# A change to a kernel

A Trainium2 kernel in Tile. Each change is traced through the code before it is run; then its result is given, and at the end why.

## The inputs

From the reference program:

~~~python
D_MODEL = 1024
BATCH = 1
SEQ = 1024
DEPTH = 1
PLE_DIM = 256
NORM_EPS = 1e-6
SSD_HEADS = 8
SSD_HEAD_DIM = 64
SSD_WIDTH = SSD_HEADS * SSD_HEAD_DIM
SSD_GROUPS = 2
SSD_STATE = 128
SSD_CONV = 4
SSD_CHUNK = 128
SSD_CONV_CH = SSD_WIDTH + 2 * SSD_GROUPS * SSD_STATE
DIFF_HEADS = 4
DIFF_QK_DIM = 32
DIFF_V_DIM = 2 * DIFF_QK_DIM
DIFF_QK_WIDTH = DIFF_HEADS * 2 * DIFF_QK_DIM
DIFF_WIDTH = DIFF_HEADS * DIFF_V_DIM
Q_BLOCK = 128
REL_BUCKETS = 32
REL_MAX_DIST = 128
MLSTM_HEADS = 4
MLSTM_HEAD_DIM = 64
MLSTM_WIDTH = MLSTM_HEADS * MLSTM_HEAD_DIM
MLSTM_CHUNK = 128
MIX_WIDTH = SSD_WIDTH + DIFF_WIDTH + MLSTM_WIDTH
FFN_HIDDEN = 256 * (-(-(8 * D_MODEL) // (3 * 256)))
IN_SPLITS = (SSD_WIDTH, SSD_CONV_CH, SSD_HEADS,
             DIFF_QK_WIDTH, DIFF_QK_WIDTH, DIFF_WIDTH,
             MLSTM_WIDTH, MLSTM_WIDTH, MLSTM_WIDTH, MLSTM_WIDTH, MLSTM_HEADS, MLSTM_HEADS)
IN_COLS = sum(IN_SPLITS)
kernel_name = "hybrid_ssd_diffattn_mlstm_trunk"
~~~

The reference program's inputs, by name, type and shape:

~~~text
x: float32 [1, 1024, 1024]
p: float32 [1, 1, 1024, 256]
norm1_w: float32 [1, 1024]
w_in: float32 [1, 1024, 3344]
ssd_conv_w: float32 [1, 4, 1024]
ssd_conv_b: float32 [1, 1024]
ssd_dt_bias: float32 [1, 8]
ssd_a_log: float32 [1, 8]
ssd_d: float32 [1, 8]
ssd_norm_w: float32 [1, 512]
diff_lq1: float32 [1, 32]
diff_lk1: float32 [1, 32]
diff_lq2: float32 [1, 32]
diff_lk2: float32 [1, 32]
diff_norm_w: float32 [1, 64]
rel_bias: float32 [32, 4]
mlstm_i_bias: float32 [1, 4]
mlstm_f_bias: float32 [1, 4]
mlstm_norm_w: float32 [1, 256]
w_out: float32 [1, 1024, 1024]
norm2_w: float32 [1, 1024]
w_ffn_gate: float32 [1, 1024, 2816]
w_ffn_up: float32 [1, 1024, 2816]
w_ffn_down: float32 [1, 2816, 1024]
ple_gate_w: float32 [1, 1024, 1024]
ple_proj_w: float32 [1, 256, 1024]
final_norm_w: float32 [1024]
~~~

## The kernel

This version passes the check below. Parts that the changes do not touch are left out, as marked.

~~~python
import math
from contextlib import ExitStack, contextmanager
import numpy as np
import concourse.bass as bass
import concourse.tile as tile
from concourse import mybir
from concourse.masks import make_identity
from concourse._compat import with_exitstack
F32 = mybir.dt.float32
F32R = mybir.dt.float32r
AF = mybir.ActivationFunctionType
ALU = mybir.AluOpType
AX = mybir.AxisListType
PSUM = bass.MemoryType.PSUM
DRAM = bass.MemoryType.DRAM
P = 128
S = 1024
D = 1024
NT = S // P
KT = D // P
H2 = 512
EPS = 1e-6
FF = 2816
NF = FF // P
FGROUPS = [2] * 11
C_Z, C_XBC, C_DT, C_DQ, C_DK, C_DV = 0, 512, 1536, 1544, 1800, 2056
C_MQ, C_MK, C_MV, C_MO, C_MI = 2312, 2568, 2824, 3080, 3336
SMALL = 99
def layout(i):
# ... lines 30 to 38 left out
    tiles = [w[:, c:c + P] for c in c0]
# ... lines 40 to 42 left out
    gu = np.stack([np.asarray(i["w_ffn_gate"])[0], np.asarray(i["w_ffn_up"])[0]])
# ... lines 44 to 47 left out
    def col(v, n):
        return np.asarray(v).reshape(n, P).T
    def row(v):
        return np.broadcast_to(np.asarray(v).reshape(1, -1), (P, np.asarray(v).size))
    cwt = np.asarray(i["ssd_conv_w"])[0].reshape(4, 8, P).transpose(2, 1, 0).reshape(P, 32)
    dsk = np.asarray(i["ssd_d"])[0].reshape(4, 2).T
    o["small"] = np.concatenate([
        cwt, col(i["ssd_conv_b"], 8), col(i["ssd_norm_w"], 4), col(i["mlstm_norm_w"], 2),
        np.tile(np.asarray(i["diff_norm_w"])[0], 2)[:, None], np.repeat(dsk, 64, axis=0),
# ... lines 57 to 68 left out
class InOrder:
    def __init__(self, tc, pe):
        self.tc, self.pe, self.last = tc, pe, None
    def _behind(self, ins):
        if self.last is not None:
            self.tc.add_manual_dep(ins.ins, self.last.name, mybir.DependencyInfo(
                mybir.DependencyClass.NoSync, mybir.DependencyReason.DATA), reason="program order")
        self.last = ins.ins
        return ins
    def matmul(self, *args, **kw):
        return self._behind(self.pe.matmul(*args, **kw))
    def transpose(self, *args, **kw):
        return self._behind(self.pe.transpose(*args, **kw))
@with_exitstack
def trunk(ctx: ExitStack, tc: tile.TileContext, a, out):
# ... lines 84 to 86 left out
    const = ctx.enter_context(tc.tile_pool(name="const", bufs=1))
    raw = ctx.enter_context(tc.tile_pool(name="raw", bufs=1))
    stream = ctx.enter_context(tc.tile_pool(name="stream", bufs=2))
    gp = ctx.enter_context(tc.tile_pool(name="gp", bufs=4))
    ymp = ctx.enter_context(tc.tile_pool(name="ymp", bufs=2))
    dram = ctx.enter_context(tc.tile_pool(name="dram", bufs=1, space=DRAM))
    def right(name, bufs=1):
        return tc.alloc_tile_pool(name=name, bufs=bufs, side="right", reuse_waits="tile")
    def left(name, bufs=1):
        return tc.alloc_tile_pool(name=name, bufs=bufs, side="left", reuse_waits="tile")
    def psum(name, bufs):
        return tc.alloc_tile_pool(name=name, bufs=bufs, space=PSUM, reuse_waits="tile")
    ident = const.tile([P, P], F32, name="ident")
    make_identity(nc, ident)
    ones = const.tile([P, P], F32, name="ones")
    pool.memset(ones, 1.0)
    tri = const.tile([P, P], F32, name="tri")
    pool.affine_select(tri, ones, pattern=[[1, P]], compare_op=ALU.is_ge, fill=0.0, base=0, channel_multiplier=-1)
    mhalf = const.tile([P, 16], F32, name="mhalf")
    pool.memset(mhalf, -0.5)
    def split(src, hi, lo, eng):
        act.copy(hi, src)
        eng.tensor_tensor(lo, src, hi.bitcast(F32), ALU.subtract)
    def load_split(src, hi, lo, eng, pl=None, bufs=1):
        r_ = (pl or raw).tile([P] + list(hi.shape)[1:], F32, tag="raw", name="raw", bufs=bufs)
        sync.dma_start(r_, src)
        split(r_, hi, lo, eng)
    def mm3_steps(ps, pairs):
        n = len(pairs)
        for i, (lh, ll, rh, rl) in enumerate(pairs):
            pe.matmul(ps, lh, rh, start=(i == 0), stop=False)
            pe.matmul(ps, lh, rl, start=False, stop=False)
            pe.matmul(ps, ll, rh, start=False, stop=(i == n - 1))
            yield
    def mm3(ps, pairs):
        for _ in mm3_steps(ps, pairs):
            pass
    up = left("up", 4)
    def parts(half, name):
        return [[up.tile([P, 4, H2], F32R, tag="AB"[half], name=f"{name}{half}{i}{j}") for j in range(2)]
                for i in range(2)]
    uT = [parts(half, "uT") for half in range(2)]
    def uh(half, k):
        return uT[half][0][k // 4][:, k % 4, :]
    def ul(half, k):
        return uT[half][1][k // 4][:, k % 4, :]
    pj = psum("pj", 2)
    zp = right("zp", 1)
    p1pre = right("p1pre", 1)
    dv = p1pre.tile([P, NT, 256], F32, name="dv")
    p0 = right("p0", 1)
    arena = ymp.tile([P, 4 * H2], F32, tag="ym", name="arena")
    used = [0]
    def carve(parts_, *shape):
        n = math.prod(shape)
        v = arena[0:parts_, used[0]:used[0] + n]
        used[0] += n
        return v if len(shape) == 1 else v.rearrange(
            "p (a b) -> p a b", b=shape[1]) if len(shape) == 2 else v.rearrange(
            "p (a b c) -> p a b c", b=shape[1], c=shape[2])
    gt = carve(P, NT, 16)
    ps0 = psum("ps0", 2)
    GW = 272
    wdvh = p0.tile([P, KT, GW], F32R, name="wdvh")
    wdvl = p0.tile([P, KT, GW], F32R, name="wdvl")
    sm = const.tile([P, SMALL], F32, name="sm")
    lq = p0.tile([P, P], F32, name="lq")
    buckets = p0.tile([32, 388], F32, name="buckets")
# ... lines 155 to 164 left out
    n2w = sm[:, 75:83]
    n1w = sm[:, 83:91]
    fnw = sm[:, 91:99]
    def rstd(ps, n, width, pl, eps=None):
        ms = pl.tile([P, width], F32, tag=f"ms{width}", name="ms", bufs=1)
        if eps is None:
            dve.tensor_scalar(ms, ps, 1.0 / n, EPS, ALU.mult, ALU.add)
        else:
            dve.scalar_tensor_tensor(ms, ps, 1.0 / n, eps, ALU.mult, ALU.add)
        rs = pl.tile([P, width], F32, tag=f"rs{width}", name="rs", bufs=1)
        pool.tensor_tensor(rs, ms, mhalf[:, :width], ALU.pow)
        return rs
    def token_rstd(sq, ps, n, pl):
        nt = sq.shape[-1] // P
        for t in range(nt):
            pe.matmul(ps[:, t:t + 1], sq[:, t * P:(t + 1) * P], ones[:, 0:1], start=True, stop=True)
        return rstd(ps[:, 0:nt], n, nt, pl)
    def spread(rs, pb):
        for t in range(rs.shape[-1]):
            pe.transpose(pb[:, t * P:(t + 1) * P], rs[:, t:t + 1].to_broadcast([P, P]), ident)
    @contextmanager
    def late(n):
        tc.cur_priority += n
        yield
        tc.cur_priority -= n
    def w_tile():
        return stream.tile([P, 2, KT, P], F32R, tag="st8", name="w")
    def split_w(src, w):
        for k in range(0, KT, 2):
            split(src[:, k:k + 2], w[:, 0, k:k + 2], w[:, 1, k:k + 2], pool)
    def load_w(src):
        w = w_tile()
        r_ = raw.tile([P, KT, P], F32, tag="raw", name="raw")
        sync.dma_start(r_, src)
        split_w(r_, w)
        return w
    KS = ((5, 6), (4, 5))
    XQ = 4
    xt = [[gp.tile([P, 4, H2], F32, tag="g8", name="xt") for _ in range(2)] for _ in range(2)]
    def x_tokens(t0, n):
        half, c = t0 // H2, slice(t0 % H2, t0 % H2 + n)
        return [xt[half][k // 4][:, k % 4, c] for k in range(KT)]
    def load_x(t0, n):
        half, m = t0 // H2, H2 // n
        for k in range(0, KT, m):
            sync.dma_start(xt[half][k // 4][:, k % 4:k % 4 + m, t0 % H2:t0 % H2 + n],
                           x[k * P:(k + m) * P, t0:t0 + n].rearrange("(i p) s -> p i s", p=P))
    def x_squares(t0, n):
        v = x_tokens(t0, n)
        ssq = p0.tile([P, n], F32, tag="ssq", name="ssq", bufs=2)
        act.activation(ssq, v[0], AF.Square)
        for k in range(1, KT):
            sq = p0.tile([P, n], F32, tag="sq", name="sq", bufs=4)
            act.activation(sq, v[k], AF.Square)
            dve.tensor_tensor(ssq, ssq, sq, ALU.add)
        return token_rstd(ssq, ps0.tile([P, 4], F32, tag="st", name="st", bufs=1), D, p0)
    def norm1(t0, n, rs):
        half, c = t0 // H2, slice(t0 % H2, t0 % H2 + n)
        pb = ps0.tile([P, n], F32, tag="rb", name="rb", bufs=1)
        spread(rs, pb)
        for k, v in enumerate(x_tokens(t0, n)):
            un = p0.tile([P, n], F32, tag="un", name="un", bufs=3)
            dve.scalar_tensor_tensor(un, v, n1w[:, k:k + 1], pb, ALU.mult, ALU.mult)
            split(un, uh(half, k)[:, c], ul(half, k)[:, c], dve)
    warm = p0.tile([P, 1], F32, name="warm")
# ... lines 230 to 232 left out
    wqk = ymp.tile([P, 2, KT, P], F32, tag="ym", name="wqk")
    wdv = []
    for kk in range(0, KT, 2):
# ... lines 236 to 238 left out
        w_ = p0.tile([P, 2, GW], F32, tag="wdv", name="wdv", bufs=4)
# ... lines 240 to 244 left out
    skew = dram.tile([4, P * 384], F32, name="skew")
    rows = dram.tile([4, 384], F32, name="rows")
    def bias_rows():
        pb = pj.tile([4, 384], F32, tag="pj", name="pb")
        pe.matmul(pb, rb, oh, start=True, stop=True)
        bs = p0.tile([4, 384], F32, name="bs")
        act.copy(bs, pb)
        sync.dma_start(rows, bs)
        sync.dma_start(skew.rearrange("h (p u) -> p h u", u=384), rows[None].to_broadcast([P, 4, 384]))
# ... lines 254 to 262 left out
    q_d = [dram.tile([P, 4, S], F32, name=f"q_d{i}") for i in range(2)]
    k_d = [dram.tile([P, 4, S], F32, name=f"k_d{i}") for i in range(2)]
    def qk_evac(dst, parts_, scale):
        def evac(ps, half):
            c = slice(half * H2, (half + 1) * H2)
            t_ = gp.tile([P, 4, H2], F32, tag="g8", name="qk")
            act.activation(t_[:, 0, :], ps, AF.Copy, scale=scale)
            dve.tensor_copy(t_[:, 1, :].bitcast(F32R), t_[:, 0, :])
            dve.tensor_tensor(t_[:, 2, :], t_[:, 0, :], t_[:, 1, :], ALU.subtract)
            for r, part in enumerate(parts_):
                sync.dma_start(dst[r * 32:(r + 1) * 32, :, c].rearrange("d m s -> (d m) s"), t_[:, 1 + part, :])
        return evac
    def q_evac(hp):
        return qk_evac(q_d[hp], (0, 0, 1, 1), -(32.0 ** -0.5))
    def k_evac(hp):
        return qk_evac(k_d[hp], (0, 1, 0, 1), 1.0)
    def proj_pairs(w, half):
        return [(w[:, 0, k, :], w[:, 1, k, :], uh(half, k), ul(half, k)) for k in range(KT)]
    def dv_steps(half, t, name):
        c = slice(t * P, (t + 1) * P)
        ps = ps0.tile([P, GW], F32, tag="pd", name=name, bufs=4)
        return ps, mm3_steps(ps, [(uh(half, k)[:, c], ul(half, k)[:, c], wdvh[:, k, :], wdvl[:, k, :])
                                  for k in range(KT)])
    def dv_evac(half, t, ps):
        act.copy(dv[:, 4 * half + t, :], ps[:, 0:256])
        dve.tensor_copy(gt[:, 4 * half + t, :], ps[:, 256:272])
    pq, pk = (pj.tile([P, H2], F32, tag="pj", name=n) for n in ("pq", "pk"))
    pds = []
    for t0 in (0, 256):
# ... lines 292 to 295 left out
            ps, st = dv_steps(0, t, "pd")
# ... lines 297 to 310 left out
    pq, pk = (pj.tile([P, H2], F32, tag="pj", name=n) for n in ("pq", "pk"))
    for _ in zip(mm3_steps(pq, proj_pairs(wq, 1)), mm3_steps(pk, proj_pairs(wk, 1))):
# ... lines 313 to 316 left out
        ps, st = dv_steps(1, t, "pd")
        for _ in st:
# ... lines 319 to 325 left out
    SCB = 3
    psa = psum("psa", 2)
    def projections():
        n, w = 0, None
        while True:
# ... lines 331 to 333 left out
            else:
                w = w or load_w(a["w_tiles"][i])
                nxt = None
                for half in range(2):
                    ps = pj.tile([P, H2], F32, tag="pj", name="pj")
# ... lines 339 to 349 left out
    def next_w(n):
        for i, _ in jobs[n + 1:]:
            if i is not None:
                return load_w(a["w_tiles"][i])
        return None
# ... lines 355 to 357 left out
    def fill(us):
        owed[0] += us
        while owed[0] > 0 and done[0] < len(jobs):
            step()
    def step():
        if not running:
            running.append(projections())
        owed[0] -= next(running[0])
    def finish(n):
        while done[0] < n:
            step()
        owed[0] = 0.0
        if rest[0]:
            rest[0]()
            rest[0] = None
    G = (4.0, 2.5, 3.0, 3.0, 2.5)
    nacs = const.tile([P, NT, 8], F32, name="nacs")
    dtv = const.tile([P, NT, 8], F32, name="dtv")
    dst = const.tile([P, NT, 8], F32, name="dst")
    cdec = const.tile([P, NT, 8], F32, name="cdec")
    rg = const.tile([P, NT, 4], F32, name="rg")
    es = const.tile([P, NT, 4], F32, name="es")
    em = const.tile([P, NT, 4], F32, name="em")
    nlam = const.tile([P, 1], F32, name="nlam")
    acs_d = dram.tile([64, P], F32, name="acs_d")
    nmx_d = dram.tile([32, P], F32, name="nmx_d")
    wi_d = dram.tile([32, P], F32, name="wi_d")
# ... lines 385 to 407 left out
    pcs = psa.tile([P, 2, NT, 12], F32, tag="pt", bufs=6 - SCB, name="pcs")
# ... lines 409 to 411 left out
    cs = carve(P, 2, NT, 12)
# ... lines 413 to 421 left out
    ptr = psa.tile([P, 2, P], F32, tag="pt", bufs=6 - SCB, name="ptr")
# ... lines 423 to 432 left out
    psm = psa.tile([P, 4, 64], F32, tag="pt", bufs=6 - SCB, name="psm")
# ... lines 434 to 469 left out
    LATE = 600
    AHEAD = 3
    AW = 5
    L1, L2, L3 = 200, 0, -100
    R, F = (34, 42), (2.5, 0.8, 8.0)
    SF, ME, MF = (1.9, 1.9), 0.6, (2.2, 2.2, 2.2)
    bcg, xg = [], []
    def conv_job(i, dst_, j, d):
        prev = [None]
        def evac(ps, half):
            st = p1.tile([P, 3 + H2], F32, tag="cst", name="cst", bufs=2)
# ... lines 481 to 486 left out
            if not dst_:
                dst_.extend(gp.tile([P, 4, H2], F32, tag="g8", name="conv") for _ in range(2))
# ... lines 489 to 494 left out
    ym = [ymp.tile([P, 4, H2], F32, tag="ym", name=f"ym{i}") for i in range(2)]
    last_exp = [None]
    asum = const.tile([P, 2, 16], F32, name="asum")
    def attention(hp):
        tb = p1.tile([P, 1280], F32, tag="tb", name="tb", bufs=2)
        pool.memset(tb[:, 256:1024], 0.0)
        for hl, o in ((0, 1024), (1, 0)):
# ... lines 502 to 506 left out
        def load_keys(i):
            ks[i] = p1.tile([P, 4, H2], F32R, tag="ks", name="ks", bufs=2)
            pool.dma_start(ks[i], k_d[hp][:, :, i * H2:(i + 1) * H2])
        for qb in (range(NT - 1, -1, -1) if hp == 0 else range(NT)):
# ... lines 511 to 514 left out
            q_ = p1.tile([P, 4, P], F32R, tag="qs", name="qs", bufs=2)
            pool.dma_start(q_, q_d[hp][:, :, qb * P:(qb + 1) * P])
            def col(hl, b, qb=qb):
                return b if hl == 0 or qb == 0 else (b - (qb - 1)) % (qb + 1)
            def runs(hl):
                o = []
                for b in range(qb + 1):
                    if o and col(hl, b) == o[-1][2] + o[-1][1] and col(hl, b) % 4 and b % 4:
                        o[-1][1] += 1
                    else:
                        o.append([b, 1, col(hl, b)])
                return o
# ... lines 527 to 529 left out
    def head(hp, qb, hl, q_, ks, tb, col, runs, pv):
# ... lines 531 to 533 left out
        nm = p1.tile([P, 4], F32, tag="nm", name="nm", bufs=6)
        rs0 = asum[:, qb // 4, 4 * (qb % 4) + 2 * hp + hl:4 * (qb % 4) + 2 * hp + hl + 1]
        rs = p1.tile([P, 1], F32, tag="rs", name="rs", bufs=6)
        t_ = tb[:, 1280 - kl:1280] if hl == 0 else tb[:, 0:kl] if qb else tb[:, P:2 * P]
        for m in range(2):
            hm = 2 * hl + m
            if qb >= 4:
                em_ = p1.tile([P, S], F32, tag=f"e{m}", name="e", bufs=3 - m)
            elif m == 0:
                em_ = p1.tile([P, S], F32, tag=f"e{hl}", name="e", bufs=3 - hl)
# ... lines 544 to 546 left out
            for c0 in range(0, qb + 1, 4):
                ps = psa.tile([P, H2], F32, tag="sc", name="sc", bufs=SCB)
# ... lines 549 to 562 left out
        with late(L2):
            rr_ = p1.tile([P, 1], F32, tag="rr", name="rr", bufs=6)
# ... lines 565 to 568 left out
        for b0 in range(0, qb + 1, 4):
            n = min(4, qb + 1 - b0)
            tp = psa.tile([P, 4, P], F32, tag="pt", bufs=6 - SCB, name="tp")
# ... lines 572 to 574 left out
            t_ = zp.tile([P, 4, P], F32, tag="t2", name="aT", bufs=3)
# ... lines 576 to 578 left out
            if hl == 0 and b0 == 0:
                pv[0] = psa.tile([P, P], F32, tag="pt", bufs=6 - SCB, name="pv")
# ... lines 581 to 588 left out
        order = [(hp, qb) for hp in range(2) for qb in (range(NT - 1, -1, -1) if hp == 0 else range(NT))
                 for _ in range(2)]
        rate = [R[hp] / (4 * sum(qb + AW for qb in range(NT))) for hp in range(2)]
        src = (head_ for hp in range(2) for head_ in attention(hp))
# ... lines 593 to 623 left out
    mq = [p2.tile([P, 2, H2], F32, name=f"mq{i}") for i in range(2)]
    mk = [p2.tile([P, 2, H2], F32, name=f"mk{i}") for i in range(2)]
    v1 = p2.tile([P, NT, 4, 65], F32, name="v1")
    pool.memset(v1[:, :, :, 64:65], 1.0)
    def mx(shape, name):
        return psx.tile([P] + shape, F32, tag="mx", name=name)
    p2a = right("p2a", 1)
    def copy_job(i, dst_, j, scale):
        def evac(ps, half):
            act.activation(dst_[half][:, j, :], ps, AF.Copy, scale=scale)
        return i, evac
    def v_job(i, j):
        def evac(ps, half):
            st = zp.tile([P, H2], F32, tag="t2", name="vst", bufs=3)
            act.copy(st, ps)
            def by_token():
                tp = mx([4, P], "vtp")
                for b in range(4):
                    pe.transpose(tp[:, b, :], st[:, b * P:(b + 1) * P], ident)
                dve.tensor_copy(v1[:, 4 * half:4 * half + 4, 2 * j:2 * j + 2, 0:64],
                                tp.rearrange("p b (h e) -> p b h e", h=2))
            return by_token
        return i, evac
    state = [None, None]
    cst = [p2.tile([P, 4, 65], F32, name=f"cst{i}") for i in range(2)]
    for i in range(2):
        pool.memset(cst[i], 0.0)
    def ssd_chunk(c, g):
        half, cc = c // 4, slice((c % 4) * P, (c % 4 + 1) * P)
# ... lines 653 to 656 left out
        ar = p2a.tile([P, 4, P], F32, tag="ar", name="ar", bufs=3)
        sync.dma_start(ar, acs_d[c * 8 + 4 * g:c * 8 + 4 * g + 4, :].rearrange("(o h) l -> o h l", o=1)
                       .to_broadcast([P, 4, P]))
        dm = p2a.tile([P, 4, P], F32, tag="dm", name="dm", bufs=3)
# ... lines 661 to 665 left out
        cbm = p2a.tile([P, P], F32, tag="cbm", name="cbm", bufs=2)
# ... lines 667 to 671 left out
        xdt = p2a.tile([P, 4, 64], F32, tag="xdt", name="xdt", bufs=3)
# ... lines 673 to 676 left out
        if c < NT - 1:
            pb_ = mx([P], "pb_")
            pe.transpose(pb_, bT, ident)
            bn = p2a.tile([P, P], F32, tag="bn", name="bn", bufs=2)
            act.copy(bn, pb_)
            xds = p2a.tile([P, 4, 64], F32, tag="xds", name="xds", bufs=2)
            dve.tensor_tensor(xds, xdt, dst[:, c, hs, None].to_broadcast([P, 4, 64]), ALU.mult)
        yield
        py = mx([2, P], "py")
# ... lines 686 to 693 left out
        if c < NT - 1:
            pst = mx([4, 64], "pst")
            pe.matmul(pst, bn, xds, start=True, stop=True)
            new = p2a.tile([P, 4, 64], F32, tag="prev", name="prev", bufs=4)
# ... lines 698 to 707 left out
        yield
    def pipeline(units, lag, fills):
        units = list(units)
        n = len(units)
        for u in range(n + lag * (len(fills) - 1)):
            for i, us in enumerate(fills):
                if 0 <= u - lag * i < n:
                    next(units[u - lag * i])
                    fill(us)
    def mlstm_chunk(c):
        half, cc = c // 4, slice((c % 4) * P, (c % 4 + 1) * P)
        qT = mq[half][:, :, cc]
        kT = mk[half][:, :, cc]
        w = p2.tile([P, 4, P], F32, tag="w", name="w", bufs=2)
# ... lines 722 to 724 left out
        wi = p2.tile([P, 2, P], F32, tag="wi", name="wi", bufs=2)
# ... lines 726 to 740 left out
        if c > 0:
            qw = p2.tile([P, 2, P], F32, tag="qw", name="qw", bufs=2)
            pool.tensor_tensor(qw, qT, wi, ALU.mult)
        if c < NT - 1:
            ke = p2.tile([P, 4, 64], F32, tag="ke", name="ke", bufs=2)
# ... lines 746 to 769 left out
        den = p2.tile([P, 4], F32, tag="den", name="den", bufs=2)
# ... lines 771 to 774 left out
        ht = p2.tile([P, 4, 64], F32, tag="ht", name="ht", bufs=2)
        dve.tensor_tensor(ht, pn[:, :, 0:64], den[:, :, None].to_broadcast([P, 4, 64]), ALU.mult)
        sq = p2.tile([P, 4, 64], F32, tag="hsq", name="hsq", bufs=1)
        dve.tensor_tensor(sq, ht, ht, ALU.mult)
        ss = p2.tile([P, 4], F32, tag="hss", name="hss", bufs=2)
# ... lines 780 to 800 left out
    sel = const.tile([P, 2], F32, name="sel")
# ... lines 802 to 804 left out
    dnw8 = const.tile([P, 1], F32, name="dnw8")
    dve.tensor_scalar(dnw8, dnw, 1.0 - (0.8 - 0.6 * math.exp(0.0)), None, ALU.mult)
    def z_job(j):
        def evac(ps, half):
            zt = t2("zt")
            act.activation(zt, ps, AF.Tanh, scale=0.5)
            dve.scalar_tensor_tensor(zt, zt, 1.0, ps, ALU.add, ALU.mult)
            y = xg[half][:, j, :]
            dve.scalar_tensor_tensor(y, zt, 0.5, y, ALU.mult, ALU.mult)
        return 18 + j, evac
    og = {}
    def o_job(j):
        def evac(ps, half):
            og[half, j] = t2("og", "og", 4)
            act.activation(og[half, j], ps, AF.Tanh, scale=0.5)
            dve.tensor_scalar(og[half, j], og[half, j], 0.5, 0.5, ALU.mult, ALU.add)
            if j == 1:
                with late(LATE * half):
                    o_gate(half)
                    split_y(half, ym[half], 1)
        return 22 + j, evac
    def o_gate(half):
        for j in range(2):
            y = ym[half][:, 2 + j, :]
            dve.tensor_tensor(y, y, og[half, j], ALU.mult)
    def ms_tile():
        return psn.tile([P, H2], F32, tag="ms", name="ms", bufs=1)
    def attention_norm(half):
        ps = ms_tile()
        for j in range(2):
            sq = zp.tile([P, H2], F32, tag="t2", name="sq", bufs=3)
# ... lines 836 to 841 left out
        for j in range(2):
            rx = zp.tile([P, 4, 2, 64], F32, tag="t2", name="rx", bufs=3)
# ... lines 844 to 862 left out
        pb = mx([H2], "pb") if half == 0 else ms_tile()
# ... lines 864 to 867 left out
    yT = [None, None]
    def split_y(half, src, i):
        if yT[half] is None:
            yT[half] = parts(half, "yT")
        for j in range(4):
            split(src[:, j, :], yT[half][0][i][:, j, :], yT[half][1][i][:, j, :], dve)
    ht_ = [[None, None], [None, None]]
    free8 = [(gp, "g8"), (gp, "g8"), (gp, "g8"), (ymp, "ym")]
    def load_h(half, jj):
        pl_, tg_ = free8[2 * half + jj]
        ht_[half][jj] = pl_.tile([P, 4, H2], F32, tag=tg_, name=f"h{half}{jj}")
        sync.dma_start(ht_[half][jj], x[jj * H2:(jj + 1) * H2, half * H2:(half + 1) * H2]
                       .rearrange("(i p) s -> p i s", p=P))
    p2c = right("p2c", 1)
    def t2(name, tag="t2", bufs=4):
        return p2c.tile([P, H2], F32, tag=tag, name=name, bufs=bufs)
    for jj in range(2):
        load_h(0, jj)
    sn = [ssd_norm(half) for half in range(2)]
    def ssd_norm_job(half):
        return None, lambda: next(sn[half])
    def y_job(half):
        def ready():
            with late(LATE * half):
                next(sn[half])
                split_y(half, xg[half], 0)
        return None, ready
# ... lines 895 to 913 left out
    for j in range(8):
        if j in (0, 7):
            w_ = stream.tile([P, 2, KT, P], F32R, tag="st8", name="wo")
            load_split(a["w_out"][j], w_[:, 0], w_[:, 1], dve)
        else:
            r_ = p3.tile([P, KT, P], F32, tag="raw", name="raw", bufs=3)
            sync.dma_start(r_, a["w_out"][j])
            w_ = p3.tile([P, 2, KT, P], F32R, name=f"wo{j}")
            split(r_, w_[:, 0], w_[:, 1], dve)
        wo.append(w_)
    pso = psum("pso", 1)
    u2T = [None, None]
    def h(half, j):
        return ht_[half][j // 4][:, j % 4, :]
    sq2 = {}
    def norm2(half, stat, wide):
        rs = token_rstd(sq2[half], stat(), D, const)
        yield
        pb = wide()
        spread(rs, pb)
        u2T[half] = parts(half, "u2T")
        for k in range(8):
            un = zp.tile([P, H2], F32, tag="t2", name="un", bufs=3)
            dve.scalar_tensor_tensor(un, h(half, k), n2w[:, k:k + 1], pb, ALU.mult, ALU.mult)
            split(un, u2T[half][0][k // 4][:, k % 4, :], u2T[half][1][k // 4][:, k % 4, :], dve)
        yield
    for half in range(2):
        if half == 1:
# ... lines 942 to 944 left out
            n2 = norm2(0, ms_tile, lambda: pso.tile([P, H2], F32, tag="rb2", name="rb2", bufs=1))
        order = (0, 7, 1, 2, 3, 4, 5, 6)
        for j in order:
            ps = pso.tile([P, H2], F32, tag="po", name="po", bufs=3)
# ... lines 949 to 951 left out
            if j == order[0]:
                ssq = zp.tile([P, H2], F32, tag="ssq", name="ssq", bufs=1)
                act.activation(ssq, h(half, j), AF.Square)
            else:
                sq = zp.tile([P, H2], F32, tag="t2", name="sq", bufs=3)
                act.activation(sq, h(half, j), AF.Square)
                pool.tensor_tensor(ssq, ssq, sq, ALU.add)
            if half == 1 and j in order[0:2]:
                next(n2)
        sq2[half] = ssq
    pso.release()
    psn.release()
    p3.release()
    pj.release()
    p4 = right("p4", 1)
    psf = psum("psf", 1)
    def u4(name):
        return p4.tile([P, S], F32R, tag="u4", name=name, bufs=12)
    f0 = 0
    for gsz in FGROUPS:
        fs = range(f0, f0 + gsz)
        f0 += gsz
        hid, wd, wgu = [], [], []
        for f in fs:
            if f % 2 == 0:
                gu, guh = (stream.tile([P, 2, KT, P], F32R, tag="st8", name="gu") for _ in range(2))
            else:
                gu = gp.tile([P, 2, KT, P], F32R, tag="g8", name="gu")
                guh = ymp.tile([P, 2, KT, P], F32R, tag="ym", name="guh")
            rp = (raw, 1) if f == 0 else (p4, 3)
            load_split(a["w_gu"][f, :, 0], guh[:, 0], gu[:, 0], dve, *rp)
            load_split(a["w_gu"][f, :, 1], guh[:, 1], gu[:, 1], dve if f == 0 else pool, *rp)
            wgu.append((guh, gu))
        for f in fs:
            wl, wh = u4("wl"), u4("wh")
            load_split(a["w_down"][f * P:(f + 1) * P, :], wh, wl, pool, p4, 3)
            wd.append((wh, wl))
            hid.append((u4("hh"), u4("hl")))
        for half in range(2):
            cs = slice(half * H2, (half + 1) * H2)
            for f, (guh, gu), (hh, hl) in zip(fs, wgu, hid):
                pg = psf.tile([P, H2], F32, tag="pg", name="pg", bufs=2)
                pu = psf.tile([P, H2], F32, tag="pu", name="pu", bufs=2)
                for g, ps in ((0, pg), (1, pu)):
                    mm3(ps, [(guh[:, g, k, :], gu[:, g, k, :], u2T[half][0][k // 4][:, k % 4, :],
                              u2T[half][1][k // 4][:, k % 4, :]) for k in range(KT)])
                    if f == 0 and half == 0:
                        if g == 0:
                            wide = lambda: psf.tile([P, H2], F32, tag="pd", name="rb2", bufs=4)
                            n2 = norm2(1, wide, wide)
                        next(n2)
                sl = zp.tile([P, H2], F32, tag="t2", name="sl", bufs=3)
                act.activation(sl, pg, AF.Silu)
                dve.tensor_tensor(sl, sl, pu, ALU.mult)
                split(sl, hh[:, cs], hl[:, cs], dve)
        if f0 == NF:
            pr0 = raw.tile([P, 2, H2], F32, tag="raw", name="pr", bufs=1)
            sync.dma_start(pr0, p[:, 0:H2].rearrange("(i p) s -> p i s", p=P))
            wph, wpl = (stream.tile([P, 2, D], F32R, tag="st8", name=nm) for nm in ("wph", "wpl"))
            for k in range(2):
                load_split(a["ple_proj_w"][k * P:(k + 1) * P, :], wph[:, k], wpl[:, k], dve, p4, 3)
            pp0 = ymp.tile([P, 2, 2, H2], F32R, tag="ym", name="pp0")
            ph_ = {0: (pp0[:, 0], pp0[:, 1])}
            split(pr0, *ph_[0], dve)
            wg = [gp.tile([P, 2, KT, P], F32R, tag="g8", name="wg")]
            load_split(a["ple_gate_w"][0], wg[0][:, 0], wg[0][:, 1], dve, p4, 3)
        for half in range(2):
            cs = slice(half * H2, (half + 1) * H2)
            for j in range(8):
                js = slice(j * P, (j + 1) * P)
                pd = psf.tile([P, H2], F32, tag="pd", name="pd", bufs=4)
                mm3(pd, [(wh[:, js], wl[:, js], hh[:, cs], hl[:, cs]) for (hh, hl), (wh, wl) in zip(hid, wd)])
                dve.tensor_tensor(h(half, j), h(half, j), pd, ALU.add)
    psf.release()
    p4.release()
    p5 = right("p5", 1)
    pse = psum("pse", 1)
    def load_p(t0, n):
        pr = raw.tile([P, 2, n], F32, tag="raw", name="pr", bufs=1)
        sync.dma_start(pr, p[:, t0:t0 + n].rearrange("(i p) s -> p i s", p=P))
        return pr
    def split_p(t0, n, pr):
        pp_ = ymp.tile([P, 2, 2, n], F32R, tag="ym", name="pp_")
        ph_[t0] = (pp_[:, 0], pp_[:, 1])
        split(pr, *ph_[t0], dve)
    for j in range(1, 8):
        r_ = (raw if j % 2 else p5).tile([P, KT, P], F32, tag="raw", name="raw", bufs=1)
        sync.dma_start(r_, a["ple_gate_w"][j])
        wg.append(p5.tile([P, 2, KT, P], F32R, name=f"wg{j}"))
        split(r_, wg[j][:, 0], wg[j][:, 1], dve)
    hT = [None, None]
    for half in range(2):
        hT[half] = parts(half, "hT")
        with late(LATE * half):
            for k in range(8):
                split(h(half, k), hT[half][0][k // 4][:, k % 4, :], hT[half][1][k // 4][:, k % 4, :], dve)
    groups = ((0, 512), (512, 256), (768, 256))
    def final_norm(t0, n, sums):
        half, cs = t0 // H2, slice(t0 % H2, t0 % H2 + n)
        nt = n // P
        ms = const.tile([P, nt], F32, tag=f"ms{nt}", name="ms", bufs=1)
        rs = const.tile([P, nt], F32, tag=f"rs{nt}", name="rs", bufs=1)
        for i, sq in enumerate(sums):
            st = pse.tile([P, 4], F32, tag="st", name="st", bufs=1)
            for t in range(nt):
                pe.matmul(st[:, t:t + 1], sq[:, t * P:(t + 1) * P], ones[:, 0:1], start=True, stop=True)
            if i == 0:
                dve.tensor_scalar(ms, st[:, 0:nt], 1.0 / D, EPS, ALU.mult, ALU.add)
            else:
                dve.scalar_tensor_tensor(ms, st[:, 0:nt], 1.0 / D, ms, ALU.mult, ALU.add)
        pool.tensor_tensor(rs, ms, mhalf[:, :nt], ALU.pow)
        yield
        pb = pse.tile([P, n], F32, tag="rb3", name="rb3", bufs=1)
        spread(rs, pb)
        for j in range(8):
            hj = h(half, j)[:, cs]
            dve.scalar_tensor_tensor(hj, hj, fnw[:, j:j + 1], pb, ALU.mult, ALU.mult)
            (act if t0 + n == S and j % 2 else sync).dma_start(out[j * P:(j + 1) * P, t0:t0 + n], hj)
        yield
    pend = None
    for t0, n in groups:
        half, cs = t0 // H2, slice(t0 % H2, t0 % H2 + n)
        last = t0 + n == S
        if t0:
            split_p(t0, n, load_p(t0, n))
        ph, pl = ph_[t0]
        for j in range(8):
            js = slice(j * P, (j + 1) * P)
            pp = pse.tile([P, n], F32, tag="pp", name="pp", bufs=2)
            mm3(pp, [(wph[:, k, js], wpl[:, k, js], ph[:, k, :], pl[:, k, :]) for k in range(2)])
            pg = pse.tile([P, n], F32, tag="pg", name="pg", bufs=3)
            mm3(pg, [(wg[j][:, 0, k], wg[j][:, 1, k], hT[half][0][k // 4][:, k % 4, cs],
                      hT[half][1][k // 4][:, k % 4, cs]) for k in range(KT)])
            sg = zp.tile([P, n], F32, tag="t2", name="sg", bufs=3)
# ... lines 1086 to 1089 left out
            if j == 0:
                ssq = (p5 if t0 == 512 else zp).tile([P, n], F32, tag="ssq", name="ssq", bufs=1)
                act.activation(ssq, hj, AF.Square)
            else:
                sq = zp.tile([P, n], F32, tag="t2", name="sq", bufs=3)
# ... lines 1095 to 1100 left out
    for _ in pend:
# ... lines 1102 to 1106 left out
_INS = ["x", "p", "buckets", "w_dvg", "w_tiles", "w_out", "w_gu", "w_down",
        "ple_gate_w", "ple_proj_w", "small"]
def kernel(**inputs):
# ... lines 1110 to 1115 left out
    for name in _INS:
        arr = laid[name]
        arrays[f"in_{name}_dram"] = arr
        args[name] = nc.dram_tensor(f"in_{name}_dram", arr.shape, mybir.dt.from_np(arr.dtype),
                                    kind="ExternalInput").ap()
    res = nc.dram_tensor("out_0_dram", (D, S), F32, kind="ExternalOutput").ap()
# ... lines 1122 to 1126 left out
~~~

## The check

Each version is built for the chip and then run in the instruction-level simulator with its race detector on. The run must end, and the outputs must be finite and agree with the reference within bounds. A version can fail by a data race, a semaphore race, a deadlock, NaN or inf, wrong values, a read of memory that it has not written, or a refusal by the build. The simulator fills memory that was never written with NaN and refuses most reads of bytes that still belong to an earlier tile. Tile gives a tile its slot at its first write; tiles of one tag take their slots in the order in which the code first writes them, while other ready work may be reordered; a deadlock over slots is found when the kernel is built.

## Change 1, to the kernel above

~~~diff
--- before.py
+++ after.py
@@ -22,7 +22,6 @@
 EPS = 1e-6
 FF = 2816
 NF = FF // P
-FGROUPS = [2] * 11
 C_Z, C_XBC, C_DT, C_DQ, C_DK, C_DV = 0, 512, 1536, 1544, 1800, 2056
 C_MQ, C_MK, C_MV, C_MO, C_MI = 2312, 2568, 2824, 3080, 3336
 SMALL = 99
@@ -922,21 +921,23 @@
             split(r_, w_[:, 0], w_[:, 1], dve)
         wo.append(w_)
     pso = psum("pso", 1)
-    u2T = [None, None]
     def h(half, j):
         return ht_[half][j // 4][:, j % 4, :]
+    h_d = [[dram.tile([P, 4, H2], F32, name=f"h_d{half}{jj}") for jj in range(2)] for half in range(2)]
     sq2 = {}
     def norm2(half, stat, wide):
         rs = token_rstd(sq2[half], stat(), D, const)
         yield
         pb = wide()
         spread(rs, pb)
-        u2T[half] = parts(half, "u2T")
         for k in range(8):
-            un = zp.tile([P, H2], F32, tag="t2", name="un", bufs=3)
-            dve.scalar_tensor_tensor(un, h(half, k), n2w[:, k:k + 1], pb, ALU.mult, ALU.mult)
-            split(un, u2T[half][0][k // 4][:, k % 4, :], u2T[half][1][k // 4][:, k % 4, :], dve)
-        yield
+            dve.scalar_tensor_tensor(h(half, k), h(half, k), n2w[:, k:k + 1], pb, ALU.mult, ALU.mult)
+            yield
+    def block(pl, tag, name, bufs=4):
+        return [pl.tile([P, 4, H2], F32R, tag=tag, name=name + x, bufs=bufs) for x in "hl"]
+    def split_block(src, blk, k, eng):
+        split(src, blk[0][:, k, :], blk[1][:, k, :], eng)
+    B = {}
     for half in range(2):
         if half == 1:
             with late(LATE):
@@ -956,8 +957,13 @@
                 sq = zp.tile([P, H2], F32, tag="t2", name="sq", bufs=3)
                 act.activation(sq, h(half, j), AF.Square)
                 pool.tensor_tensor(ssq, ssq, sq, ALU.add)
-            if half == 1 and j in order[0:2]:
+            act.dma_start(h_d[half][j // 4][:, j % 4, :], h(half, j))
+            if half == 1 and j == order[0]:
                 next(n2)
+            if half == 1 and j == order[1]:
+                B[1], B[2] = block(up, "A", "B11"), block(up, "A", "B21")
+                for k, _ in enumerate(n2):
+                    split_block(h(0, k), B[1 + k // 4], k % 4, dve)
         sq2[half] = ssq
     pso.release()
     psn.release()
@@ -965,64 +971,255 @@
     pj.release()
     p4 = right("p4", 1)
     psf = psum("psf", 1)
-    def u4(name):
-        return p4.tile([P, S], F32R, tag="u4", name=name, bufs=12)
-    f0 = 0
-    for gsz in FGROUPS:
-        fs = range(f0, f0 + gsz)
-        f0 += gsz
-        hid, wd, wgu = [], [], []
-        for f in fs:
-            if f % 2 == 0:
-                gu, guh = (stream.tile([P, 2, KT, P], F32R, tag="st8", name="gu") for _ in range(2))
-            else:
-                gu = gp.tile([P, 2, KT, P], F32R, tag="g8", name="gu")
-                guh = ymp.tile([P, 2, KT, P], F32R, tag="ym", name="guh")
-            rp = (raw, 1) if f == 0 else (p4, 3)
-            load_split(a["w_gu"][f, :, 0], guh[:, 0], gu[:, 0], dve, *rp)
-            load_split(a["w_gu"][f, :, 1], guh[:, 1], gu[:, 1], dve if f == 0 else pool, *rp)
-            wgu.append((guh, gu))
-        for f in fs:
-            wl, wh = u4("wl"), u4("wh")
-            load_split(a["w_down"][f * P:(f + 1) * P, :], wh, wl, pool, p4, 3)
-            wd.append((wh, wl))
-            hid.append((u4("hh"), u4("hl")))
-        for half in range(2):
-            cs = slice(half * H2, (half + 1) * H2)
-            for f, (guh, gu), (hh, hl) in zip(fs, wgu, hid):
-                pg = psf.tile([P, H2], F32, tag="pg", name="pg", bufs=2)
-                pu = psf.tile([P, H2], F32, tag="pu", name="pu", bufs=2)
-                for g, ps in ((0, pg), (1, pu)):
-                    mm3(ps, [(guh[:, g, k, :], gu[:, g, k, :], u2T[half][0][k // 4][:, k % 4, :],
-                              u2T[half][1][k // 4][:, k % 4, :]) for k in range(KT)])
-                    if f == 0 and half == 0:
-                        if g == 0:
-                            wide = lambda: psf.tile([P, H2], F32, tag="pd", name="rb2", bufs=4)
-                            n2 = norm2(1, wide, wide)
-                        next(n2)
-                sl = zp.tile([P, H2], F32, tag="t2", name="sl", bufs=3)
-                act.activation(sl, pg, AF.Silu)
-                dve.tensor_tensor(sl, sl, pu, ALU.mult)
-                split(sl, hh[:, cs], hl[:, cs], dve)
-        if f0 == NF:
+    hid_d = [dram.tile([P, S], F32, name=f"hid_d{f}") for f in range(NF)]
+    def sub(out_, x0, x1, eng=None):
+        (eng or dve).tensor_tensor(out_, x0, x1, ALU.subtract)
+    def w8_slots():
+        yield gp, "g8", 4
+        yield ymp, "ym", 2
+        for _ in range(2):
+            yield p4, "T", 6
+        while True:
+            for sl in ((gp, "g8", 4), (gp, "g8", 4), (gp, "g8", 4), (ymp, "ym", 2), (p4, "w8", 1),
+                       (gp, "g8", 4), (ymp, "ym", 2)):
+                yield sl
+    slots = w8_slots()
+    def w8(name):
+        pl, tag, bufs = next(slots)
+        return pl.tile([P, 2, 2, 4, P], F32R, tag=tag, name=name, bufs=bufs)
+    A = {}
+    def first_weights(f, sA):
+        r_ = stream.tile([P, 2, KT, P], F32, tag="st8", name="rgu", bufs=2)
+        sync.dma_start(r_, a["w_gu"][f])
+        a11, a12, a21, a22 = r_[:, 0, 0:4], r_[:, 0, 4:8], r_[:, 1, 0:4], r_[:, 1, 4:8]
+        def part(i, t, eng):
+            A[f, i] = t
+            return t[:, 0], t[:, 1], eng
+        X, Y = w8("wX"), w8("wY")
+        split(a11, *part(1, X[:, 1], dve))
+        split(a12, *part(2, Y[:, 0], pool))
+        yield
+        dve.tensor_tensor(sA, a21, a22, ALU.add)
+        split(sA, *part(5, X[:, 0], dve))
+        yield
+        sub(sA, sA, a11)
+        split(sA, *part(6, Y[:, 1], dve))
+        yield
+        Z = w8("wZ")
+        sub(sA, a12, sA)
+        split(sA, *part(3, Z[:, 0], dve))
+        yield
+        sub(a11, a11, a21)
+        split(a11, *part(7, Z[:, 1], pool))
+        yield
+        if f % 2 == 0:
+            V[0] = w8("wV")
+        split(a22, *part(4, V[0][:, f % 2], pool))
+        yield
+    V = [None]
+    bank, kept = {}, {}
+    def acc(ps, w, b, first, last):
+        for k in range(4):
+            pe.matmul(ps, w[:, 0, k, :], b[0][:, k, :], start=first and k == 0, stop=False, skip_group_check=True)
+            pe.matmul(ps, w[:, 0, k, :], b[1][:, k, :], start=False, stop=False, skip_group_check=True)
+            pe.matmul(ps, w[:, 1, k, :], b[0][:, k, :], start=False, stop=last and k == 3, skip_group_check=True)
+    def keep(f, i, ps):
+        pl, tag, bufs = (zp, "t2", 3) if i == 5 else (p4, "ot", 4)
+        kept[f, i] = pl.tile([P, H2], F32, tag=tag, name=f"c{i}", bufs=bufs)
+        act.copy(kept[f, i], ps)
+    def product(f, i):
+        if i in (1, 2, 5):
+            tag, bufs = {1: ("a", 3), 2: ("b", 2), 5: ("c", 3)}[i]
+            bank[f, tag] = psf.tile([P, H2], F32, tag=tag, name=tag, bufs=bufs)
+        ps = bank[f, {1: "a", 6: "a", 7: "a", 4: "a", 2: "b", 5: "c", 3: "c"}[i]]
+        acc(ps, A[f, i], B[i], i in (1, 2, 5), i in (2, 3, 4))
+        if i in (1, 5, 6):
+            keep(f, i, ps)
+        elif i in (2, 3):
+            g = kept[f, 1 if i == 2 else 6]
+            dve.tensor_tensor(g, g, ps, ALU.add)
+            act.activation(g, g, AF.Silu)
+        elif i == 7:
+            u, g = kept[f, 5], kept[f, 6]
+            dve.tensor_tensor(u, u, ps, ALU.add)
+            pool.tensor_tensor(u, u, g, ALU.mult)
+            sync.dma_start(hid_d[f][:, H2:], u)
+        else:
+            g = kept[f, 1]
+            dve.tensor_tensor(g, g, ps, ALU.mult)
+            sync.dma_start(hid_d[f][:, 0:H2], g)
+    sA2 = raw.tile([P, 2, 4, P], F32, tag="raw", name="sA", bufs=1)
+    fw = [first_weights(f, sA2[:, f]) for f in range(2)]
+    def both(i):
+        for f in range(2):
+            product(f, i)
+    for w_ in fw:
+        next(w_)
+    product(0, 1)
+    wide = lambda: psf.tile([P, H2], F32, tag="c", name="rb2", bufs=3)
+    n2 = norm2(1, wide, wide)
+    next(n2)
+    product(0, 2)
+    B[5], B[3] = block(up, "B", "T1"), block(up, "B", "B22")
+    for k in range(4):
+        next(n2)
+        sub(h(0, k), h(1, k), h(0, k))
+        split_block(h(0, k), B[5], k, dve)
+    product(1, 1)
+    product(1, 2)
+    for w_ in fw:
+        next(w_)
+    both(5)
+    B[6] = block(p4, "T", "T2", 6)
+    for k in range(4):
+        next(n2)
+        sub(h(0, k), h(1, 4 + k), h(0, k))
+        split_block(h(0, k), B[6], k, dve)
+    for w_ in fw:
+        next(w_)
+    both(6)
+    for k in range(4):
+        split_block(h(1, 4 + k), B[3], k, pool)
+    for k in range(4):
+        sub(h(0, 4 + k), h(0, 4 + k), h(0, k))
+    for w_ in fw:
+        next(w_)
+    both(3)
+    B[7] = block(p4, "T", "T3", 6)
+    for k in range(4):
+        sub(h(1, k), h(1, 4 + k), h(1, k))
+        split_block(h(1, k), B[7], k, dve)
+    for w_ in fw:
+        next(w_)
+    both(7)
+    B[4] = block(p4, "T", "T4", 6)
+    for k in range(4):
+        split_block(h(0, 4 + k), B[4], k, dve)
+    for w_ in fw:
+        for _ in w_:
+            pass
+    last = [(0, 4), (1, 4)]
+    for f in range(2, NF):
+        sA = raw.tile([P, 4, P], F32, tag="raw", name="sA", bufs=1)
+        for _ in first_weights(f, sA):
+            pass
+        for i in (5, 1):
+            product(f, i)
+        for fi in last:
+            product(*fi)
+        for i in (2, 6, 3, 7):
+            product(f, i)
+        last = [(f, 4)]
+    for fi in last:
+        product(*fi)
+    psf.release()
+    p4.release()
+    NP = NF // 2
+    p4 = right("p4b", 1)
+    psd = psum("psd", 1)
+    hp, sr = [], []
+    def load_pair(k):
+        pl, tag = ((up, "B"), (up, "B"), (up, "A"), (up, "A"), (up, "A"), (up, "A"), (up, "B"), (up, "B"))[k] \
+            if k < 8 else (p4, "hp")
+        t_ = pl.tile([P, 2, 2, H2], F32, tag=tag, name="hp", bufs=4 if k < 8 else 3)
+        for i in range(2):
+            sync.dma_start(t_[:, i].rearrange("p t s -> p (t s)"), hid_d[k + i * NP])
+        hp.append(t_)
+    w2 = a["w_down"].rearrange("(i k p) c -> i k p c", i=2, k=NP)
+    blocks = {1: [(0, 0)], 2: [(1, 0)], 5: [(0, 1), (1, 1)], 6: [(0, 0)], 7: [(0, 0), (0, 1)], 3: [(1, 0)], 4: [(1, 1)]}
+    wr_slots = [0]
+    def load_blocks(i, k0):
+        n = 4 // len(blocks[i])
+        wr_slots[0] += 1
+        pl, tag, bufs = ((ymp, "ym", 2), (p4, "wr", 1))[wr_slots[0] % 2]
+        t_ = pl.tile([P, n, len(blocks[i]), H2], F32, tag=tag, name="wr", bufs=bufs)
+        n = min(n, NP - k0)
+        for j, (hh_, oh_) in enumerate(blocks[i]):
+            sync.dma_start(t_[:, 0:n, j, :], w2[hh_, k0:k0 + n, :, oh_ * H2:(oh_ + 1) * H2]
+                           .rearrange("k p c -> p k c"))
+        return t_
+    def units():
+        u = 0
+        while True:
+            for sl in ((stream, "st8", 2), (stream, "st8", 2), (gp, "g8", 4), (p4, "u8", 1)):
+                yield sl
+    def last_units():
+        while True:
+            for sl in ((p4, "u8", 1), (p4, "sr", 3), (p4, "sr", 3), (p4, "sr", 3)):
+                yield sl
+    unit_slots = [units()]
+    def unit(i, k, w):
+        pl, tag, bufs = next(unit_slots[0])
+        t_ = pl.tile([P, 2, 2, H2], F32R, tag=tag, name="un", bufs=bufs)
+        b11, b12, b21, b22 = (hp[k][:, x, y] for x in range(2) for y in range(2))
+        s_ = sr[k // 4][:, k % 4] if sr else None
+        if i == 5:
+            dve.tensor_tensor(s_, w[:, 0], w[:, 1], ALU.add)
+            sub(b11, b12, b11)
+        elif i == 6:
+            sub(s_, s_, w[:, 0])
+            sub(b11, b22, b11)
+        elif i == 7:
+            sub(w[:, 0], w[:, 0], w[:, 1])
+            sub(b12, b22, b12)
+        elif i == 3:
+            sub(s_, w[:, 0], s_)
+        elif i == 4:
+            sub(b21, b21, b11)
+        x_ = s_ if i in (5, 6, 3) else w[:, 0]
+        y_ = {1: b11, 2: b21, 5: b11, 6: b11, 7: b12, 3: b22, 4: b21}[i]
+        split(x_, t_[:, 0, 0], t_[:, 0, 1], pool)
+        split(y_, t_[:, 1, 0], t_[:, 1, 1], dve)
+        return t_
+    pd = {}
+    goal = {1: (0, 0), 2: (0, 0), 5: (1, 1), 6: (1, 0), 7: (1, 1), 3: (1, 0), 4: (0, 1)}
+    for i in (1, 2, 5, 6, 7, 3, 4):
+        tag = "a" if i in (1, 6, 7, 4) else "b"
+        if i in (1, 2, 5):
+            pd[tag] = [psd.tile([P, H2], F32, tag=tag, name="pd", bufs=4) for _ in range(4)]
+        if i == 5:
+            sr += [p4.tile([P, 4, H2], F32, tag="sr", name="sr", bufs=3) for _ in range(3)]
+        if i == 4:
+            unit_slots[0] = last_units()
             pr0 = raw.tile([P, 2, H2], F32, tag="raw", name="pr", bufs=1)
-            sync.dma_start(pr0, p[:, 0:H2].rearrange("(i p) s -> p i s", p=P))
+            sync.dma_start(pr0, p[:, H2:S].rearrange("(i p) s -> p i s", p=P))
             wph, wpl = (stream.tile([P, 2, D], F32R, tag="st8", name=nm) for nm in ("wph", "wpl"))
-            for k in range(2):
-                load_split(a["ple_proj_w"][k * P:(k + 1) * P, :], wph[:, k], wpl[:, k], dve, p4, 3)
-            pp0 = ymp.tile([P, 2, 2, H2], F32R, tag="ym", name="pp0")
-            ph_ = {0: (pp0[:, 0], pp0[:, 1])}
-            split(pr0, *ph_[0], dve)
-            wg = [gp.tile([P, 2, KT, P], F32R, tag="g8", name="wg")]
-            load_split(a["ple_gate_w"][0], wg[0][:, 0], wg[0][:, 1], dve, p4, 3)
-        for half in range(2):
-            cs = slice(half * H2, (half + 1) * H2)
-            for j in range(8):
+            pwr = p4.tile([P, 2, D], F32, tag="wr", name="pwr", bufs=1)
+        for k in range(NP):
+            if i == 1:
+                load_pair(k)
+            n = 4 // len(blocks[i])
+            if k % n == 0:
+                wr = load_blocks(i, k)
+            t_ = unit(i, k, wr[:, k % n])
+            for j in range(4):
                 js = slice(j * P, (j + 1) * P)
-                pd = psf.tile([P, H2], F32, tag="pd", name="pd", bufs=4)
-                mm3(pd, [(wh[:, js], wl[:, js], hh[:, cs], hl[:, cs]) for (hh, hl), (wh, wl) in zip(hid, wd)])
-                dve.tensor_tensor(h(half, j), h(half, j), pd, ALU.add)
-    psf.release()
+                ps = pd[tag][j]
+                pe.matmul(ps, t_[:, 0, 0, js], t_[:, 1, 0], start=i in (1, 2, 5) and k == 0, stop=False, skip_group_check=True)
+                pe.matmul(ps, t_[:, 0, 0, js], t_[:, 1, 1], start=False, stop=False, skip_group_check=True)
+                pe.matmul(ps, t_[:, 0, 1, js], t_[:, 1, 0], start=False, stop=i in (2, 3, 4) and k == NP - 1,
+                          skip_group_check=True)
+                if k == NP - 1:
+                    half, oh_ = goal[i]
+                    hj = h(half, 4 * oh_ + j)
+                    dve.tensor_tensor(hj, hj, ps, ALU.add)
+            if i == 1 and k == 3:
+                for half in range(2):
+                    for jj in range(2):
+                        pl_, tg_ = free8[2 * half + jj]
+                        ht_[half][jj] = pl_.tile([P, 4, H2], F32, tag=tg_, name=f"h{half}{jj}")
+                        sync.dma_start(ht_[half][jj], h_d[half][jj])
+            if i == 4 and k == 2:
+                for kk in range(2):
+                    sync.dma_start(pwr[:, kk], a["ple_proj_w"][kk * P:(kk + 1) * P, :])
+                    split(pwr[:, kk], wph[:, kk], wpl[:, kk], pool)
+                pp0 = ymp.tile([P, 2, 2, H2], F32R, tag="ym", name="pp0")
+                ph_ = {H2: (pp0[:, 0], pp0[:, 1])}
+                split(pr0, *ph_[H2], pool)
+            if i == 4 and k == 5:
+                wg = [gp.tile([P, 2, KT, P], F32R, tag="g8", name="wg")]
+                load_split(a["ple_gate_w"][0], wg[0][:, 0], wg[0][:, 1], dve)
+    psd.release()
     p4.release()
     p5 = right("p5", 1)
     pse = psum("pse", 1)
@@ -1040,12 +1237,12 @@
         wg.append(p5.tile([P, 2, KT, P], F32R, name=f"wg{j}"))
         split(r_, wg[j][:, 0], wg[j][:, 1], dve)
     hT = [None, None]
-    for half in range(2):
+    for half in (1, 0):
         hT[half] = parts(half, "hT")
-        with late(LATE * half):
+        with late(LATE * (1 - half)):
             for k in range(8):
                 split(h(half, k), hT[half][0][k // 4][:, k % 4, :], hT[half][1][k // 4][:, k % 4, :], dve)
-    groups = ((0, 512), (512, 256), (768, 256))
+    groups = ((512, 512), (0, 256), (256, 256))
     def final_norm(t0, n, sums):
         half, cs = t0 // H2, slice(t0 % H2, t0 % H2 + n)
         nt = n // P
@@ -1066,13 +1263,13 @@
         for j in range(8):
             hj = h(half, j)[:, cs]
             dve.scalar_tensor_tensor(hj, hj, fnw[:, j:j + 1], pb, ALU.mult, ALU.mult)
-            (act if t0 + n == S and j % 2 else sync).dma_start(out[j * P:(j + 1) * P, t0:t0 + n], hj)
+            (act if t0 == 256 and j % 2 else sync).dma_start(out[j * P:(j + 1) * P, t0:t0 + n], hj)
         yield
     pend = None
     for t0, n in groups:
         half, cs = t0 // H2, slice(t0 % H2, t0 % H2 + n)
-        last = t0 + n == S
-        if t0:
+        last = t0 == 256
+        if t0 != H2:
             split_p(t0, n, load_p(t0, n))
         ph, pl = ph_[t0]
         for j in range(8):
@@ -1088,7 +1285,7 @@
             hj = h(half, j)[:, cs]
             dve.tensor_tensor(hj, hj, sg, ALU.add)
             if j == 0:
-                ssq = (p5 if t0 == 512 else zp).tile([P, n], F32, tag="ssq", name="ssq", bufs=1)
+                ssq = (p5 if t0 == 0 else zp).tile([P, n], F32, tag="ssq", name="ssq", bufs=1)
                 act.activation(ssq, hj, AF.Square)
             else:
                 sq = zp.tile([P, n], F32, tag="t2", name="sq", bufs=3)
~~~

### Trace

1. Hunks in order.
 - `FGROUPS` goes.
 - `norm2` now scales `h` in place, yielding once per k. `h_d` (DRAM) receives a copy of h. `block` and `B` put operand pairs into `up` tags A and B.
 - The gate/up stage becomes seven block products (`first_weights`, `product`), in `psf` tags a 3, b 2, c 3. It uses `p4` tags T 6, ot 4, w8 1, plus `gp`, `ymp`, `stream` and `raw`. Results go to `hid_d`.
 - The down stage becomes seven products over `NP = 11` pairs, in `psd` tags a 4, b 4. It uses `p4b` tags hp 3, wr 1, u8 1, sr 3, plus `ymp`, `gp` and `up`. h is reloaded from `h_d`; `pp0`, `wph` and `wg` are prepared in its last product.
 - The PLE stage handles token half 1 first, and `groups`, `last` and `ssq` follow.

2. Is `h_d` copied before h is overwritten? `act.dma_start(h_d[half][j // 4][:, j % 4, :], h(half, j))` precedes `norm2` in program order, and the in-place `scalar_tensor_tensor` is a write after that read, which Tile orders. The line that adds the projection into h is left out. At half 1, `next(n2)` runs once at j=0, then `enumerate(n2)` makes the eight scaled rows and splits them into B[1] and B[2]. `up` tag A held yT[0], whose products are all in half 0. This closes.

3. Is the first algebra right? A is gate/up by K half; B is K half by token half.
 - S1=a21+a22, S2=S1-a11, S4=a12-S2, S3=a11-a21.
 - B[5]=B12-B11, B[6]=B22-B[5], B[7]=B22-B12, B[4]=B21-B[6], the negative of the usual T4.
 - Bank a holds P1, then P1+P6, then +P7, then +P4. Bank c holds P5, then P5+P3.
 - Gate half 0 is kept1+P2, gate half 1 is kept6+P5+P3, up half 1 is kept5 plus bank a after P7, and up half 0 is bank a after P4.
 
 These are the right sums.

4. Do the banks interfere? `start` is true only for i in (1,2,5) at k=0. The Trainium skill's PSUM page says such a matmul clears the bits of its whole bank in the quadrants written; each tile here has its own bank, 3+2+3=8. The page also allows a synchronised read of a partial sum, which `keep` does. In tag c, the statistics tile and `rb2` come first, then c of f=0, f=1 (the statistics slot) and f=2 (`rb2`, free after eight rows). This closes.

5. Do the weight slots turn over? `gp` has h00, h01, h10 and X0; `ymp` has h11 and Y0; T has X1 and Y1.
 - Z0 and Z1 want two `g8` slots: X0 ended with P5, and h00 ended with `sub(h(0, 4 + k), h(0, 4 + k), h(0, k))`. Both precede.
 - V01 finds h10 or h01, both ended by then.
 - T2 and T3 fill T to six; T4 takes X1 and Y1, used up by P6.
 - At f=2, X and V are in `ym`, Y in `w8`, Z in `g8`; at f=3, X, Y, Z are in `g8`; at f=4, X and V are in `ym` again. V4 waits for (3,4) or (4,1), and neither needs V4.
 
 No cycle here.

6. Does the space fit? p4: T 6×8192 + ot 4×2048 + w8 8192 = 65536. p4b: 24576 + 8192 + 8192 + 24576 = 65536. Around them: raw 4096, stream 16384, gp 32768, ymp 16384, up 65536, zp 8192, together 143360. Printed const tiles come to about 3.8 KB. The sum is about 212.7 thousand bytes against about 208 KiB. It fits narrowly on printed lines, but const tiles in unprinted lines cannot be counted, so this stays open.

7. Is the down algebra right? `blocks` gives A11, A12, then (A21, A22), A11, (A11, A21), A12, A22. `unit` forms S1, S2, S3, S4 and T1, T2, T3, -T4 in the order 1,2,5,6,7,3,4, each operand still intact when read. `goal` adds P1 and P2 to C11, P5 to C22, U2 to C12, U3 to C22, P5+P3 to C12 and U3+P4 to C21. Right. `hp` in `up` takes T1's slots, then B11/B21, then B22's, each released by the last f.

8. Who holds `ym` in the down stage? `ymp` is `bufs=2`. At i=1, k=3 the reload of `ht_[1][1]` goes through `free8[3] = (ymp, "ym")`. It is added to by goals (1,1) and read to the end of the kernel, so one slot stays taken. `load_blocks` alternates, odd calls to `(p4, "wr", 1)` and even calls to `(ymp, "ym", 2)`. With one slot left, a single even load at a time is fine, and it is released after its units.

9. Which loads fall in i=4? With n=4 the calls come at k=0,4,8 (three); with n=2 at k=0,2,4,6,8,10 (six). i=1: 1–3; i=2: 4–6; i=5: 7–12; i=6: 13–15; i=7: 16–21; i=3: 22–24; i=4: 25, 26, 27. So k=0 is call 25 (`wr`), k=4 is call 26 (`ym`) and k=8 is call 27 (`wr`).

10. What does `pp0` do to that? At i=4, k=2, `pp0 = ymp.tile([P, 2, 2, H2], F32R, tag="ym", ...)` is first written by `split(pr0, *ph_[H2], pool)`. It takes the slot of call 24, ended with product 3. Now `ym` holds h11 and `pp0`. Call 26 at k=4 wants a third slot.
 - `pp0` is read only by `mm3(pp, ...)` of the group at t0=512, after `psd.release()`.
 - That group's matmuls stand behind those of i=4, k=4..10 (`self.last` chain), and they need hT, which needs h after product 4.
 - The matmuls of k=4 need `unit(4, 4, wr[:, 0])`, which reads call 26's tile.
 
 So call 26 waits for `pp0`, `pp0` for the PLE matmuls, and those for call 26.

11. Could reordering avoid it? Loading call 26 before `pp0` would, but tiles of one tag are first written in code order, and k=2 stands before k=4. Nor can h11 leave: `hj = h(half, 4 * oh_ + j)` and the later PLE adds use it. The cycle stands on every schedule.

12. What of `pwr` in tag wr? It is written at k=2 while call 25 is needed until k=3. The unit of k=3 does not need `pwr`, so it can be scheduled first. Call 27 then follows `pwr`, whose splits end by themselves. Not a cycle.

13. Weighing: the arithmetic of both stages is sound and the PSUM use closes. The space total is very tight and partly unseen, so a refusal for space is possible. The certain fault is the third tenant of the two-slot `ym` tag in the last down product, which should be reported as a slot deadlock when the kernel is built.

Verdict before the run: it deadlocks (chance of passing: 5 in 100).

### Result

The version deadlocked.

~~~text
DeadlockException: Deadlock detected!
Tile wr_9881 (needed by I-9882, InstDMACopy from kernel.py::1138) is waiting for a slot of tag 'ym' of pool 'ymp' (bufs=2); all of that tag's slots are held by h11_8546, pp0_9860.
Tile raw_10038 (needed by I-10039, InstDMACopy from kernel.py::1236) is waiting for a slot of tag 'raw' (without tag= or offset=, a tile's tag is its name) of pool 'raw' (bufs=1); all of that tag's slots are held by raw_10028.
Tile hT101_10064 (needed by I-10075, InstTensorCopy from kernel.py::107) is waiting for a slot of tag 'B' of pool 'up' (bufs=4); all of that tag's slots are held by hT100_10063, hT110_10065, hp_8590, hp_8610.
If the tiles on a line above must be live at the same time, raise bufs= for their tag or give some of them another tag.
  line 1319, in kernel: with _tile.TileContext(nc) as tc:
~~~

## Trying a fix

Step 10 found this fault: `wr_9881` is call 26, and `h11_8546` and `pp0_9860` hold both `ym` slots. The `raw` and `up` lines of the message look downstream. A repair must first write `pp0` after call 26 has served k=4 to 7, which needs no space.

~~~diff
--- before.py
+++ after.py
@@ -1214,8 +1214,8 @@
                     sync.dma_start(pwr[:, kk], a["ple_proj_w"][kk * P:(kk + 1) * P, :])
                     split(pwr[:, kk], wph[:, kk], wpl[:, kk], pool)
+            if i == 4 and k == 8:
                 pp0 = ymp.tile([P, 2, 2, H2], F32R, tag="ym", name="pp0")
                 ph_ = {H2: (pp0[:, 0], pp0[:, 1])}
                 split(pr0, *ph_[H2], pool)
-            if i == 4 and k == 5:
                 wg = [gp.tile([P, 2, KT, P], F32R, tag="g8", name="wg")]
                 load_split(a["ple_gate_w"][0], wg[0][:, 0], wg[0][:, 1], dve)
~~~

Call 26 now takes the slot of call 24, and `pp0` follows once `unit(4, 7, ...)` has read call 26; call 27 uses `wr`. `wg[0]` stays behind `pp0`, so `pr0` leaves `raw` before its load. No tile grows. `pwr` still ends by its own splits. The remaining risk is a fault that the deadlock hid: a race or a numerical bound. The slot cycle itself should be gone. Chance of passing: 77 in 100.

The patched version passed the check.

The run confirms that writing `pp0` after call 26 breaks the slot cycle; the patched version was not run on a chip. The patch cures the fault, and gives up the early split of `pp0` and loading of `wg[0]`. "must" is too strong: in `load_blocks`, sending call 26 to `wr` is another place to mend. The `up` line is not "downstream" but a link of the cycle. Moving `wg[0]` was not tested alone.

## Why change 1 failed

The deciding rule is the stated one: Tile gives a slot at the first write, in code order within a tag. Before the change, `pp0` was also first written behind the last `guh` of `ym`, but no later load of the down stage used that tag. The change let `load_blocks` do so.

The `up` line closes the cycle. The readers of `pp0` are the PLE matmuls at `t0 == H2`, whose group needs hT of token half 1. Tag B serves the pairs k=0, 1, 6 and 7, so the two `hp` holders are likely k=6 and k=7. The units of `i == 4` still read these, and their other operand there is call 26. The matmuls that read `pp0` do not read hT themselves. Tag `pp` has two tiles, so the later ones wait until an earlier one is emptied. The lines that do so are left out; they likely combine it with `pg`, whose matmuls read hT. Thus call 26 waits for `pp0`, `pp0` for a group that needs the rest of hT, and hT for units that need call 26.

The same group closes the cycle in other ways too. The `pp` and `pg` tiles take five PSUM banks after `psd`, which filled all eight, so at least one of them lies on a tag `a` bank that product 4 uses until k=10. The group also reads the later `wg` tiles. The `raw` line is one of their loads, behind a tile whose split likely waits for space in `p5` that product 4 still uses.

On a chip. The build stops while the instructions are being ordered, so no program exists and nothing reaches a chip.

The trace in hindsight. Steps 8 to 11 decided it: h11 keeps one `ym` slot, and the counted calls put the k=4 load third in line. Step 10 is false where it says that hT "needs h after product 4": `goal[4]` is `(0, 1)`, so product 4 adds only to token half 0, while the group at t0=512 reads half 1, finished after product 3. Its "`self.last` chain" rests on the binding of `pe`, which is left out. Its conclusion stands through links that the trace missed, among them the tag B slots that hT of half 1 must take over from the `hp` pairs of product 4. Step 8's "to the end of the kernel" is too long, since half 1 is now the first PLE group, but h11 does outlast the down stage. Step 2 leaned on left-out lines for the adding of the projection. Step 6's open space doubt is settled by the patched version, which builds with every tile size unchanged. The sums in steps 3, 4 and 7 are borne out by its pass, and so is step 12 on `pwr`.

To carry over. When a change parks a long-lived tile in a tag that a rotating loader also uses, count the loader's calls by hand up to that point. Where the parked tiles leave the loader no free slot, check that no later load of that tag must be consumed before a parked tile's readers can run.
